# A change to a kernel

A Trainium2 kernel in Tile for eight cores. Each change is traced through the code before it is run; then its result is given, and at the end why.

## The inputs

From the reference program:

~~~python
D_MODEL = 2048
BATCH = 1
SEQ = 1024
DEPTH = 1
PLE_DIM = 256
D_MIX = D_MODEL
D_GLA = D_MIX // 2
D_SB = D_MIX - D_GLA
GLA_HEADS = 4
GLA_DK = (D_GLA // 2) // GLA_HEADS
GLA_DV = D_GLA // GLA_HEADS
GLA_GATE_RANK = 16
GLA_TAU = 16.0
GLA_CHUNK = 64
SB_HEADS = 8
SB_DH = D_SB // SB_HEADS
SB_BLOCK = 128
EPS = 1e-6
GLA_QK = GLA_HEADS * GLA_DK
SPLITS = [GLA_QK, GLA_QK, D_GLA, D_GLA, GLA_GATE_RANK, D_SB, D_SB, D_SB, D_SB]
D_IN = sum(SPLITS)
kernel_name = "hybrid_gla_stickbreaking_parallel_heads"
_drawn_inputs = setup_float32
def setup_float32(seed: int = 0) -> dict:
    key = jax.random.key(0)
    ks = jax.random.split(key, 12)
    f32 = jnp.float32
    x = jax.random.normal(ks[0], (BATCH, SEQ, D_MODEL), f32)
    p = jax.random.normal(ks[1], (DEPTH, BATCH, SEQ, PLE_DIM), f32)
    g_pre = 1.0 + 0.02 * jax.random.normal(ks[2], (DEPTH, D_MODEL), f32)
    w_in = jax.random.normal(ks[3], (DEPTH, D_MODEL, D_IN), f32) * D_MODEL ** -0.5
    w_a2 = jax.random.normal(ks[4], (DEPTH, GLA_GATE_RANK, GLA_QK), f32) * GLA_GATE_RANK ** -0.5
    b_a = 0.1 * jax.random.normal(ks[5], (DEPTH, GLA_QK), f32)
    g_gla_head = 1.0 + 0.02 * jax.random.normal(ks[6], (DEPTH, GLA_DV), f32)
    w_out = jax.random.normal(ks[7], (DEPTH, D_MIX, D_MODEL), f32) * D_MIX ** -0.5
    g_post = 1.0 + 0.02 * jax.random.normal(ks[8], (DEPTH, D_MODEL), f32)
    w_ple_gate = jax.random.normal(ks[9], (DEPTH, D_MODEL, D_MODEL), f32) * D_MODEL ** -0.5
    b_ple_gate = 0.02 * jax.random.normal(ks[10], (DEPTH, D_MODEL), f32)
    w_ple_proj = jax.random.normal(ks[11], (DEPTH, PLE_DIM, D_MODEL), f32) * PLE_DIM ** -0.5
    return {"x": x, "p": p, "g_pre": g_pre, "w_in": w_in, "w_a2": w_a2, "b_a": b_a,
            "g_gla_head": g_gla_head, "w_out": w_out, "g_post": g_post,
            "w_ple_gate": w_ple_gate, "b_ple_gate": b_ple_gate, "w_ple_proj": w_ple_proj}
def setup_float32(seed=0):
    import zlib
    import numpy as np
    out = dict(_drawn_inputs(seed))
    spreads = {}
    factors = {}
    for name, (base, spread) in spreads.items():
        noise = np.random.default_rng([zlib.crc32(name.encode()), seed]).standard_normal(out[name].shape)
        drawn = base * np.exp(spread * noise) if base else spread * noise
        out[name] = __import__('jax').numpy.asarray(drawn.astype(out[name].dtype))
    for name, factor in factors.items():
        out[name] = (out[name] * factor).astype(out[name].dtype)
    return out
def setup_inputs():
    return {k: jnp.asarray(v).astype(jnp.bfloat16) for k, v in setup_float32(0).items()}
~~~

## The kernel

This version passes the check below.

~~~python
import concourse.bass as bass
from concourse import mybir
from concourse.kernels.custom_comms.mesh import (
    tile_mesh_alltoall_device,
)
from concourse.libnrt import CoreAddress, get_dma_mask_from_physical, logical_to_physical_core_id
from contextlib import ExitStack
F32 = mybir.dt.float32
BF = mybir.dt.bfloat16
ACT = mybir.ActivationFunctionType
OP = mybir.AluOpType
GROUPS = [list(range(8))]
P = 128
EPS = 1e-6
KB = 1024
CL = 1e17
def input_shard_spec():
    return {
        "x": (None, ("core_a", "core_b", "hbm"), None),
        "p": (None, None, ("core_a", "core_b", "hbm"), None),
        "w_a2": (None, None, ("core_a", "core_b")),
        "b_a": (None, ("core_a", "core_b")),
        "g_gla_head": (None, "hbm"),
    }
def kernel(tc, ins, outs):
    with ExitStack() as es:
        build(tc, ins, outs, es)
def route(arm, dst):
    base = arm.logical - arm.logical % 8
    phys = logical_to_physical_core_id(base + dst, arm.node_id_4)
    to = CoreAddress.from_physical(phys)
    return to.pnc, to.rid, get_dma_mask_from_physical(arm.pa.phys % 128, phys % 128)
def route_in(arm, src, dst):
    base = arm.logical - arm.logical % 8
    a = logical_to_physical_core_id(base + src, arm.node_id_4)
    b = logical_to_physical_core_id(base + dst, arm.node_id_4)
    return get_dma_mask_from_physical(a % 128, b % 128)
class Filler:
    def __init__(self):
        self.q = []
    def add(self, g):
        self.q.append(g)
    def run(self, n):
        while n > 0 and self.q:
            try:
                next(self.q[0])
                n -= 1
            except StopIteration:
                self.q.pop(0)
    def drain(self):
        self.run(10 ** 9)
    def drain_first(self, k):
        left = len(self.q) - k
        while len(self.q) > max(left, 0):
            try:
                next(self.q[0])
            except StopIteration:
                self.q.pop(0)
def build(tc, ins, outs, es):
    nc = tc.nc
    x, p_in, w_in = ins["x"], ins["p"], ins["w_in"]
    out = outs[0]
    pid = nc.sync.partition_id()
    head = pid // 2
    const = es.enter_context(tc.tile_pool(name="const", bufs=1))
    big = es.enter_context(tc.tile_pool(name="big", bufs=1))
    att = es.enter_context(tc.tile_pool(name="att", bufs=1))
    work = es.enter_context(tc.tile_pool(name="work", bufs=2))
    mmp = es.enter_context(tc.tile_pool(name="mm", bufs=4, space=bass.MemoryType.PSUM))
    zzp = es.enter_context(tc.tile_pool(name="zz", bufs=2, space=bass.MemoryType.PSUM))
    trp = es.enter_context(tc.tile_pool(name="tr", bufs=1, space=bass.MemoryType.PSUM))
    pop = es.enter_context(tc.tile_pool(name="po", bufs=1, space=bass.MemoryType.PSUM))
    def mm(w=512, name="mm"):
        return mmp.tile([P, w], F32, name=name, tag="mm")
    wr = w_in[0].rearrange("(k p) c -> p k c", p=P)
    def wload(dst, off, k0=0, k1=16):
        nc.sync.dma_start(out=dst[:, k0:k1, :], in_=wr[:, k0:k1, bass.ds(off, dst.shape[-1])])
    wG = big.tile([P, 16, 128], BF, name="wG", offset=32 * KB)
    wsg = big.tile([P, 16, 128], BF, name="wsg", offset=36 * KB)
    wC = big.tile([P, 16, 128], BF, name="wC", offset=40 * KB)
    wqk = big.tile([P, 16, 256], BF, name="wqk", offset=44 * KB)
    wA = big.tile([P, 16, 128], BF, name="wA", offset=52 * KB)
    wB = big.tile([P, 16, 128], BF, name="wB", offset=56 * KB)
    xown = big.tile([P, 2048], BF, name="xown", offset=61 * KB)
    pieces = [(0, 2), (2, 2), (4, 4), (8, 4), (12, 4)]
    xs = [big.tile([P, nk, P], BF, name=f"xs{j}", offset=69 * KB + k0 * 256) for j, (k0, nk) in enumerate(pieces)]
    xq = [big.tile([P, 8, nk * P], BF, name=f"xq{j}", offset=2 * k0 * KB) for j, (k0, nk) in enumerate(pieces)]
    where = {k0 + i: (j, i) for j, (k0, nk) in enumerate(pieces) for i in range(nk)}
    nc.sync.dma_start(out=xown[:, 0:512], in_=x[0, :, 0:512])
    gprow = const.tile([16, P], BF, name="gprow")
    nc.scalar.dma_start(out=gprow[:], in_=ins["g_pre"][0].rearrange("(k p) -> k p", p=P))
    nc.scalar.dma_start(out=xown[:, 512:2048], in_=x[0, :, 512:2048])
    wlr = big.tile([P, 16, 16], BF, name="wlr", offset=115 * KB)
    wa2 = const.tile([16, P], BF, name="wa2")
    nc.scalar.dma_start(out=wa2[:], in_=ins["w_a2"][0])
    ba = const.tile([P, 1], BF, name="ba")
    nc.scalar.dma_start(out=ba[:], in_=ins["b_a"][0].rearrange("(p o) -> p o", o=1))
    def wpiece(k0, k1):
        wload(wG, head * P + (pid % 2) * 512, k0, k1)
        wload(wB, pid * P + 1024, k0, k1)
        wload(wA, pid * P + 5136, k0, k1)
    wpiece(0, 2)
    nc.sync.dma_start(out=wlr[:], in_=wr[:, :, 3072:3088])
    ident = const.tile([P, P], BF, name="ident")
    ones_pp = const.tile([P, P], BF, name="ones_pp")
    nc.gpsimd.memset(ones_pp[:], 1.0)
    zreg = nc.gpsimd.to_reg(0.0)
    nc.gpsimd.affine_select(ident[:], ones_pp[:], [[-1, P]], OP.is_equal, zreg, base=0, channel_multiplier=1)
    mhalf = const.tile([P, 4], F32, name="mhalf")
    nc.gpsimd.memset(mhalf[:], -0.5)
    onesf = big.tile([P, P], F32, name="onesf", offset=112 * KB)
    nc.gpsimd.memset(onesf[:], 1.0)
    pen0 = work.tile([P, P], BF, name="pen0", bufs=1)
    nc.gpsimd.memset(pen0[:], -1e30)
    pen = const.tile([P, P], BF, name="pen")
    nc.gpsimd.affine_select(pen[:], pen0[:], [[1, P]], OP.is_ge, zreg, base=0, channel_multiplier=-1)
    keep = const.tile([P, P], BF, name="keep")
    nc.gpsimd.affine_select(keep[:], ones_pp[:], [[1, P]], OP.is_ge, zreg, base=0, channel_multiplier=-1)
    zeros = const.tile([P, 1], BF, name="zeros")
    nc.gpsimd.memset(zeros[:], 0.0)
    cmask = const.tile([P, 4, P], BF, name="cmask")
    nc.gpsimd.memset(cmask[:], 1.0)
    nc.gpsimd.memset(cmask[:, :, 0:1], 0.0)
    S = att.tile([P, 8, P], BF, name="S")
    nc.gpsimd.memset(S[:], 0.0)
    vsb = att.tile([P, 8, P], BF, name="vsb")
    vg = att.tile([P, 8, P], BF, name="vg")
    gateg = att.tile([P, 8, P], BF, name="gateg")
    scale = float(128 ** -0.5)
    def pow_rstd(dst, ssq, n, width, name):
        r = work.tile([P, width], F32, name=name)
        nc.vector.tensor_scalar(r[:], ssq, 1.0 / n, EPS, OP.mult, OP.add)
        nc.gpsimd.tensor_tensor(dst, r[:], mhalf[:, 0:width], OP.pow)
    es.enter_context(tc.manual_schedule(engines={mybir.EngineType.PE, mybir.EngineType.SP}))
    warm = mm(512, "warm")
    def keep_warm(n):
        for _ in range(n):
            nc.tensor.matmul(warm[:].rearrange("p (r t) -> p r t", r=4), ones_pp[:], ones_pp[:].unsqueeze(1).broadcast_to([P, 4, P]), start=True, stop=True)
    keep_warm(3)
    gT = trp.tile([P, 16], BF, name="gTp", tag="tr")
    nc.tensor.transpose(gT[:], gprow[:], ident[0:16, 0:16])
    gpre = const.tile([P, 16], BF, name="gpre")
    sx = work.tile([P, 2], F32, name="sx")
    junk = big.tile([P, 2048], BF, name="junk", offset=117 * KB)
    rrs = big.tile([P, 129], F32, name="rrs", offset=113 * KB)
    rra = att.tile([P, 8, 129], F32, name="rra")
    lro = big.tile([16, P], BF, name="lro", offset=114 * KB)
    lrT = big.tile([16, 8, P], BF, name="lrT", offset=145 * KB)
    lrp = []
    cb = ExitStack()
    cc = cb.enter_context(tc.collective(replica_groups=GROUPS, shared_outs=[t[:] for t in xq] + [rra[:], lrT[:]], sems=7))
    mb = ExitStack()
    mb.enter_context(tc.manual_schedule(engines={mybir.EngineType.Activation, mybir.EngineType.DVE, mybir.EngineType.Pool}))
    gate_t = const.tile([1, 8], BF, name="gate_t")
    def x_send(j):
        cc.remote_dma_broadcast_einops(xq[j][:], xs[j][:].rearrange("p k t -> p (k t)"), remote_sem=cc.sems[j], repeat="R p f -> S p R f")
    for j, (k0, nk) in enumerate(pieces):
        tp = (zzp, zzp, trp, pop, zzp)[j].tile([P, nk, P], BF, name="tp", tag=("zz", "zz", "tr", "po", "zz")[j])
        for k in range(nk):
            nc.tensor.transpose(tp[:, k, :], xown[:, (k0 + k) * P:(k0 + k + 1) * P], ident[:])
        if j == 0:
            nc.vector.tensor_copy(gpre[:], gT[:])
        nc.vector.tensor_tensor(xs[j][:], tp[:], gpre[:, k0:k0 + nk].unsqueeze(2).broadcast_to([P, nk, P]), OP.mult)
        if j < 3:
            x_send(j)
        if j in (0, 2):
            nc.sync.dma_start(out=gate_t[0:1, 2 * j:2 * j + 2], in_=xs[j][0:1, 0, 0:2])
            wpiece(2 + j, 4 + 2 * j)
    nc.scalar.activation(junk[:, 0:512], xown[:, 0:512], ACT.Square, accum_out=sx[:, 0:1])
    nc.scalar.activation(junk[:, 512:2048], xown[:, 512:2048], ACT.Square, accum_out=sx[:, 1:2])
    sx1 = work.tile([P, 1], F32, name="sx1")
    nc.vector.reduce_sum(sx1[:], sx[:], axis=mybir.AxisListType.X)
    pow_rstd(rrs[:, 128:129], sx1[:], 2048, 1, "pre")
    for j in range(3):
        cc.wait_inc(cc.sems[j], 16, acquire=[xq[j][:]])
    def lr_mm(a, b):
        if not lrp:
            lrp.append(trp.tile([16, P], F32, name="lrp", tag="tr"))
        for k in range(a, b):
            j, kk = where[k]
            nc.tensor.matmul(lrp[0][:], wlr[:, k, :], xs[j][:, kk, :], start=(k == 0), stop=(k == 15))
    def row_scale():
        dg = big.tile([P, P], F32, name="dg", offset=116 * KB)
        nc.vector.tensor_scalar(dg[:], ident[:], rrs[:, 128:129], None, OP.mult)
        rr_ps = pop.tile([P, P], F32, name="rr", tag="po")
        nc.tensor.matmul(rr_ps[:], onesf[:], dg[:], start=True, stop=True)
        nc.vector.tensor_copy(rrs[:, 0:128], rr_ps[:])
        nc.vector.tensor_tensor(lro[:], lrp[0][:], rrs[0:16, 0:128], OP.mult)
        cc.remote_dma_broadcast_einops(rra[:], rrs[:], remote_sem=cc.sems[5], repeat="R p f -> S p R f")
        cc.remote_dma_broadcast_einops(lrT[:], lro[:], remote_sem=cc.sems[6], repeat="R p f -> S p R f")
        x_send(3)
        x_send(4)
        nc.sync.dma_start(out=gate_t[0:1, 6:8], in_=lro[0:1, 0:2])
        wpiece(8, 12)
        wpiece(12, 16)
        for j in range(3, 5):
            cc.wait_inc(cc.sems[j], 16, acquire=[xq[j][:]])
        cc.wait_inc(cc.sems[5], 16, acquire=[rra[:]])
        cc.wait_inc(cc.sems[6], 16, acquire=[lrT[:]])
    def xl(i, k):
        j, kk = where[k]
        return xq[j][:, i, kk * P:(kk + 1) * P]
    def xr(n, k):
        j, kk = where[k]
        return xq[j][:, 4 * n:4 * n + 4, kk * P:(kk + 1) * P]
    def projN(wt, i, width):
        ps = mm(width, "psN")
        for k in range(16):
            nc.tensor.matmul(ps[:], xl(i, k), wt[:, k, :], start=(k == 0), stop=(k == 15))
        return ps
    def genT(wt, c0, n, evac):
        ps = mm(512, "psT")
        for k in range(16):
            nc.tensor.matmul(ps[:].rearrange("p (r t) -> p r t", r=4), wt[:, k, c0:c0 + P], xr(n, k), start=(k == 0), stop=(k == 15))
            if k % 4 == 3 and k < 15:
                yield
        evac(ps, slice(n * 512, (n + 1) * 512))
        yield
    def allof(g):
        for _ in g:
            pass
    qT = big.tile([P, 1024], BF, name="qT", offset=147 * KB)
    kT = big.tile([P, 1024], BF, name="kT", offset=149 * KB)
    sgT = big.tile([P, 1024], BF, name="sgT", offset=137 * KB)
    mine = big.tile([P, 1024], BF, name="mine", offset=143 * KB)
    gqk = big.tile([P, 2, 1024], BF, name="gqk", offset=157 * KB)
    def ev_q(ps, sl):
        nc.scalar.copy(qT[:, sl], ps[:])
    def rows(sl):
        return rra[:, sl.start // P:sl.stop // P, 0:128]
    def t4(ap):
        return ap.rearrange("p (r t) -> p r t", r=4)
    def cols(h):
        return rra[:, 4 * h:4 * h + 4, 128:129].broadcast_to([P, 4, P])
    def ev_k(ps, sl):
        nc.vector.tensor_tensor(t4(kT[:, sl]), t4(ps[:]), rows(sl), OP.mult)
    def ev_sg(ps, sl):
        u = work.tile([P, 512], BF, name="usg", tag="h1")
        nc.vector.tensor_tensor(t4(u[:]), t4(ps[:]), rows(sl), OP.mult)
        sg = work.tile([P, 512], BF, name="sgs", tag="h2", bufs=1)
        nc.scalar.activation(sg[:], u[:], ACT.Sigmoid)
        nc.vector.tensor_tensor(sgT[:, sl], u[:], sg[:], OP.mult)
    ba32 = const.tile([P, 1], F32, name="ba32")
    nc.vector.tensor_copy(ba32[:], ba[:])
    IT = 1.0 / 16.0
    B = big.tile([P, 8, P], F32, name="B", offset=139 * KB)
    dec = att.tile([P, 8, 1], F32, name="dec")
    ei = att.tile([P, 8, P], BF, name="ei")
    e0 = att.tile([P, 8, P], BF, name="e0")
    eq = att.tile([P, 8, P], BF, name="eq")
    ek = [att.tile([P, 8, (s + 1) * 32], BF, name=f"ek{s}") for s in range(4)]
    def g2(w, name):
        return big.tile([P, 4, w], F32, name=name, tag="g2", bufs=10, offset=109 * KB)
    def decay_a(n):
        cs = slice(n * 4, (n + 1) * 4)
        pa = trp.tile([P, 512], F32, name="pa", tag="tr")
        nc.tensor.matmul(pa[:], wa2[:], lrT[:, cs, :].rearrange("p c t -> p (c t)"), start=True, stop=True)
        a1, a2 = g2(P, "a1"), g2(P, "a2")
        f1, f2 = (t[:].rearrange("p c t -> p (c t)") for t in (a1, a2))
        nc.scalar.activation(f2, pa[:], ACT.Abs, bias=ba32[:, 0:1])
        nc.vector.tensor_scalar(f1, pa[:], ba32[:, 0:1], 0.0, OP.add, OP.min)
        nc.scalar.activation(f2, f2, ACT.Exp, scale=-1.0)
        nc.scalar.activation(f2, f2, ACT.Ln, bias=1.0)
        nc.vector.tensor_tensor(f1, f1, f2, OP.subtract)
        nc.vector.tensor_tensor_scan(B[:, cs, :].rearrange("p c t -> p (c t)"), cmask[:].rearrange("p c t -> p (c t)"), f1, 0.0, OP.mult, OP.add)
    def decay_b(n):
        cs = slice(n * 4, (n + 1) * 4)
        Bn = B[:, cs, :]
        nc.scalar.activation(dec[:, cs, :], Bn[:, :, P - 1:P], ACT.Exp, scale=IT)
        nc.scalar.activation(ei[:, cs, :], Bn, ACT.Exp, scale=IT)
        d0 = g2(P, "d0")
        eng = nc.vector if n == 0 else nc.gpsimd
        eng.tensor_tensor(d0[:], Bn[:, :, P - 1:P].broadcast_to([P, 4, P]), Bn, OP.subtract)
        nc.scalar.activation(e0[:, cs, :], d0[:], ACT.Exp, scale=IT)
        dq = g2(P, "dq")
        for s in range(4):
            ref = Bn[:, :, s * 32 + 15:s * 32 + 16].broadcast_to([P, 4, 32])
            nc.vector.tensor_tensor(dq[:, :, s * 32:(s + 1) * 32], Bn[:, :, s * 32:(s + 1) * 32], ref, OP.subtract)
        nc.scalar.activation(eq[:, cs, :], dq[:], ACT.Exp, scale=IT)
        nc.vector.tensor_scalar(eq[:, cs, :], eq[:, cs, :], CL, None, OP.min)
        for s in range(4):
            wdt = (s + 1) * 32
            ref = Bn[:, :, s * 32 + 15:s * 32 + 16].broadcast_to([P, 4, wdt])
            dk = g2(wdt, "dk")
            eng.tensor_tensor(dk[:], ref, Bn[:, :, 0:wdt], OP.subtract)
            e = ek[s][:, cs, :]
            nc.scalar.activation(e, dk[:], ACT.Exp, scale=IT)
            nc.vector.tensor_scalar(e[:, :, s * 32:wdt], e[:, :, s * 32:wdt], CL, None, OP.min)
    pT = const.tile([P, 2, P], BF, name="pT")
    def p_trans():
        tp = trp.tile([P, 2, P], BF, name="tpp", tag="tr")
        for k in range(2):
            nc.tensor.transpose(tp[:, k, :], pin[:, k * P:(k + 1) * P], ident[:])
        nc.scalar.copy(pT[:], tp[:])
    nc.scalar.preload_act_table_set("natural_log_exp_and_others")
    rsp = const.tile([P, 8, 1], F32, name="rsp")
    rsn = const.tile([P, 8, 1], F32, name="rsn")
    psA = [mm(512, f"psA{h}") for h in range(2)]
    psG = [mm(512, f"psG{h}") for h in range(2)]
    psB = [zzp.tile([P, 512], F32, name="psB", tag="zz") for _ in range(2)]
    def stream(k):
        st, sp = k == 0, k == 15
        for n in range(2):
            nc.tensor.matmul(psG[n][:].rearrange("p (r t) -> p r t", r=4), wG[:, k, :], xr(n, k), start=st, stop=sp)
        for w_, ps in ((wB, psB), (wA, psA)):
            for i in range(8):
                nc.tensor.matmul(ps[i // 4][:, (i % 4) * P:(i % 4 + 1) * P], xl(i, k), w_[:, k, :], start=(st and i % 4 == 0), stop=sp, skip_group_check=True)
    lr_mm(0, 4)
    stream(0)
    lr_mm(4, 16)
    row_scale()
    mb.close()
    cb.close()
    wload(wqk[:, :, 0:128], pid * P + 3088)
    wload(wqk[:, :, 128:256], pid * P + 4112)
    wload(wsg, pid * P + 6160)
    wload(wC, pid * P + 2048)
    ghead = const.tile([P, P], BF, name="ghead")
    nc.sync.dma_start(out=ghead[:], in_=ins["g_gla_head"][0:1, :].broadcast_to([P, P]))
    pin = const.tile([P, 256], BF, name="pin")
    nc.sync.dma_start(out=pin[:], in_=p_in[0, 0])
    bple = const.tile([4, 512], BF, name="bple")
    nc.sync.dma_start(out=bple[:], in_=ins["b_ple_gate"][0].rearrange("(n c) -> n c", n=4))
    wple = big.tile([P, 2, 2048], BF, name="wple", offset=65 * KB)
    nc.sync.dma_start(out=wple[:], in_=ins["w_ple_proj"][0].rearrange("(k p) c -> p k c", p=P))
    wov = ins["w_out"][0].rearrange("(k p) c -> p k c", p=P)
    wos = [big.tile([P, 2048], BF, name=f"wos{k}", offset=(77 + 4 * k) * KB) for k in range(8)]
    for k in range(8):
        nc.sync.dma_start(out=wos[k][:], in_=wov[:, 8 + k, :])
    with tc.collective(replica_groups=GROUPS, shared_outs=[gqk[:]], sems=1, stream="gqk") as cc:
        for k in range(1, 16):
            stream(k)
            if k == 6:
                decay_a(0)
            if k == 8:
                decay_a(1)
                decay_b(0)
                decay_b(1)
                nc.vector.tensor_scalar(rsp[:], rra[:, :, 128:129], scale, None, OP.mult)
                nc.vector.tensor_scalar(rsn[:], rra[:, :, 128:129], -scale, None, OP.mult)
        for n in range(2):
            nc.vector.tensor_tensor(t4(mine[:, n * 512:(n + 1) * 512]), t4(psG[n][:]), rra[:, 4 * n:4 * n + 4, 0:128], OP.mult)
        for h in range(2):
            nc.vector.tensor_tensor(vsb[:, 4 * h:4 * h + 4, :], t4(psA[h][:]), cols(h), OP.mult)
        for h in range(2):
            nc.vector.tensor_tensor(vg[:, 4 * h:4 * h + 4, :], t4(psB[h][:]), cols(h), OP.mult)
        gq = genT(wqk, 0, 0, ev_q)
        next(gq)
        p_trans()
        for arm in tc.SwitchCoreId([mybir.EngineType.Pool], n=512):
            me = arm.logical % 8
            par = me % 2
            pnc, rid, mask = route(arm, me ^ 1)
            cc.remote_dma(gqk[:, par, :], mine[:], remote_sem=cc.sems[0], pid=pnc, routing_id=rid, dma_engine_mask=mask)
            nc.gpsimd.tensor_copy(gqk[:, par, :], mine[:])
            cc.wait_inc(cc.sems[0], bin(route_in(arm, me ^ 1, me)).count("1"), acquire=[gqk[:, 1 - par, :]])
    allof(gq)
    allof(genT(wqk, 128, 0, ev_k))
    def genC(h):
        ps = mm(512, "psC")
        p4 = ps[:].rearrange("p (i d) -> p i d", i=4)
        for i in range(4):
            for k in range(16):
                nc.tensor.matmul(p4[:, i, :], xl(4 * h + i, k), wC[:, k, :], start=(k == 0), stop=(k == 15))
            if i < 3:
                yield
        u = work.tile([P, 4, P], BF, name="uc", bufs=1)
        nc.vector.tensor_tensor(u[:], p4, cols(h), OP.mult)
        sg = work.tile([P, 4, P], BF, name="sgc", tag="h2", bufs=1)
        nc.scalar.activation(sg[:], u[:], ACT.Sigmoid)
        nc.vector.tensor_tensor(u[:], u[:], ghead[:].unsqueeze(1).broadcast_to([P, 4, P]), OP.mult)
        nc.vector.tensor_tensor(gateg[:, 4 * h:4 * h + 4, :], u[:], sg[:], OP.mult)
        yield
    pws = []
    def p_proj():
        pw = big.tile([P, 2048], BF, name="pw", offset=157 * KB)
        pws.append(pw)
        for n in range(4):
            ps = (trp, pop, zzp, zzp)[n].tile([P, 512], F32, name="pw_ps", tag=("tr", "po", "zz", "zz")[n])
            for k in range(2):
                nc.tensor.matmul(ps[:], pT[:, k, :], wple[:, k, n * 512:(n + 1) * 512], start=(k == 0), stop=(k == 1))
            nc.scalar.copy(pw[:, n * 512:(n + 1) * 512], ps[:])
    osb = big.tile([P, 8, P], BF, name="osb", offset=135 * KB)
    ws, kaps = {}, {}
    def sb_z(i):
        n = (i + 1) * P
        lq = qT[:, i * P:(i + 1) * P]
        kap = big.tile([P, 1024], F32, name="kap", tag="f4", bufs=2, offset=109 * KB)
        beta = big.tile([P, 1024], BF, name="beta", tag="b2", bufs=2, offset=117 * KB)
        for b in range(0, n, 512):
            e = min(n, b + 512)
            z = zzp.tile([P, 512], F32, name="z", tag="zz")
            last = e == n
            nc.tensor.matmul(z[:, 0:e - b], lq, kT[:, b:e], start=True, stop=not last, skip_group_check=True)
            if last:
                nc.tensor.matmul(z[:, n - P - b:n - b], ident[:], pen[:], start=False, stop=True, skip_group_check=True)
            nc.scalar.activation(kap[:, b:e], z[:, 0:e - b], ACT.Sigmoid, scale=rsn[:, i, :])
            nc.scalar.activation(beta[:, b:e], z[:, 0:e - b], ACT.Sigmoid, scale=rsp[:, i, :])
        R = big.tile([P, 1026], BF, name="R", tag="R", offset=125 * KB)
        nc.gpsimd.memset(R[:, n + 1:n + 2], 1.0)
        nc.vector.tensor_tensor_scan(R[:, 1:n + 1][:, ::-1], kap[:, 0:n][:, ::-1], zeros[:, 0:1].broadcast_to([P, n]), 1.0, OP.mult, OP.add)
        w = big.tile([P, 1024], BF, name="w", tag=f"w{i % 2}", offset=(128 if i % 2 else 155) * KB)
        nc.vector.tensor_tensor(w[:, 0:n], beta[:, 0:n], R[:, 2:n + 2], OP.mult)
        ws[i] = w
    wTs = {}
    def sb_t(i):
        w = ws.pop(i)
        tp = trp.tile([P, 8, P], BF, name="tpw", tag="tr")
        for j in range(i + 1):
            nc.tensor.transpose(tp[:, j, :], w[:, j * P:(j + 1) * P], ident[:])
        wT = big.tile([P, 8, P], BF, name="wT", tag="c2", bufs=2, offset=121 * KB)
        nc.scalar.copy(wT[:, 0:i + 1, :], tp[:, 0:i + 1, :])
        wTs[i] = wT
    def sb_pv(i):
        wT = wTs.pop(i)
        po = pop.tile([P, P], F32, name="po", tag="po")
        for j in range(i + 1):
            nc.tensor.matmul(po[:], vsb[:, j, :], wT[:, j, :], start=(j == 0), stop=(j == i))
        if i in (2, 3, 6, 7):
            nc.scalar.copy(osb[:, i, :], po[:])
        else:
            nc.vector.tensor_tensor(osb[:, i, :], po[:], sgT[:, i * P:(i + 1) * P], OP.mult)
    q3 = gqk[:, 0, :].rearrange("p (c t) -> p c t", c=8)
    k3 = gqk[:, 1, :].rearrange("p (c t) -> p c t", c=8)
    ksT = att.tile([P, 8, P], BF, name="ksT")
    stb = big.tile([P, 8, P], BF, name="stb", offset=132 * KB + 512)
    def gla_mults():
        nc.vector.tensor_tensor(e0[:], k3, e0[:], OP.mult)
        nc.vector.tensor_tensor(eq[:], q3, eq[:], OP.mult)
        for s in range(4):
            wdt = (s + 1) * 32
            nc.vector.tensor_tensor(ek[s][:], k3[:, :, 0:wdt], ek[s][:], OP.mult)
        nc.vector.tensor_tensor(ei[:], q3, ei[:], OP.mult)
    def gla_gen():
        tp = trp.tile([P, 8, P], BF, name="tpk", tag="tr")
        for c in range(8):
            nc.tensor.transpose(tp[:, c, :], e0[:, c, :], ident[:])
        nc.scalar.copy(ksT[:], tp[:])
        yield
        stp = None
        for c in range(7):
            if c % 4 == 0:
                pk = mm(512, "pk")
                for d in range(c, min(c + 4, 7)):
                    nc.tensor.matmul(pk[:, (d % 4) * P:(d % 4 + 1) * P], ksT[:, d, :], vg[:, d, :], start=True, stop=True)
            pkc = pk[:, (c % 4) * P:(c % 4 + 1) * P]
            stc = work.tile([P, P], F32, name="stc", bufs=3)
            if c == 0:
                nc.vector.tensor_copy(stc[:], pkc)
            else:
                nc.vector.scalar_tensor_tensor(stc[:], stp[:], dec[:, c, 0:1], pkc, OP.mult, OP.add)
            nc.gpsimd.tensor_copy(stb[:, c, :], stc[:])
            stp = stc
            if c == 3:
                yield
        yield
        for hh in range(2):
            S_ps = mm(512, "S_ps")[:].rearrange("p (c j) -> p c j", c=4)
            cs = slice(hh * 4, hh * 4 + 4)
            for s in range(4):
                wdt = (s + 1) * 32
                for c in range(4):
                    cc = hh * 4 + c
                    nc.tensor.matmul(S_ps[0:wdt, c, s * 32:wdt], ek[s][:, cc, :], eq[:, cc, s * 32:wdt], start=True, stop=True)
            for s in range(4):
                wdt = (s + 1) * 32
                if s:
                    nc.scalar.copy(S[0:s * 32, cs, s * 32:wdt], S_ps[0:s * 32, :, s * 32:wdt])
                nc.vector.tensor_tensor(S[s * 32:wdt, cs, s * 32:wdt], S_ps[s * 32:wdt, :, s * 32:wdt],
                                        keep[s * 32:wdt, s * 32:wdt].unsqueeze(1).broadcast_to([32, 4, 32]), OP.mult)
            yield
        yield from gla_out()
    og = big.tile([P, 8, 130], BF, name="og", offset=130 * KB)
    ssg = work.tile([P, 8, 1], F32, name="ssg", bufs=1)
    def gla_out():
        for hh in range(2):
            cs = slice(hh * 4, hh * 4 + 4)
            po = mm(512, "pog") if hh == 0 else pop.tile([P, 512], F32, name="pog1", tag="po")
            po = po[:].rearrange("p (c j) -> p c j", c=4)
            for c4 in range(4):
                c = hh * 4 + c4
                nc.tensor.matmul(po[:, c4, :], S[:, c, :], vg[:, c, :], start=True, stop=(c == 0))
                if c:
                    nc.tensor.matmul(po[:, c4, :], ei[:, c, :], stb[:, c - 1, :], start=False, stop=True)
            for c4 in range(4):
                c = hh * 4 + c4
                junk2 = work.tile([P, P], BF, name="junk2")
                if c4 < 3:
                    nc.scalar.activation(junk2[:], po[:, c4, :], ACT.Square, scale=scale, accum_out=ssg[:, c, :])
                else:
                    t = work.tile([P, P], BF, name="junk3", bufs=1)
                    nc.vector.tensor_scalar(t[:], po[:, c4, :], scale, None, OP.mult)
                    nc.vector.scalar_tensor_tensor(junk2[:], t[:], 1.0, t[:], OP.mult, OP.mult, accum_out=ssg[:, c, :])
            nc.vector.scalar_tensor_tensor(og[:, cs, 0:128], po, scale, gateg[:, cs, :], OP.mult, OP.mult)
            nc.vector.tensor_copy(og[:, cs, 128:129], ssg[:, cs, :])
            nc.vector.tensor_tensor(og[:, cs, 129:130], ssg[:, cs, :], og[:, cs, 128:129], OP.subtract)
            yield
    rsb = att.tile([P, 8, P], BF, name="rsb")
    rg = att.tile([P, 8, 130], BF, name="rg")
    wog = [None] * 8
    gof = [44, 48, 52, 56, 73, 151, 147, 32]
    def load_wog(*ks):
        for k in ks:
            wog[k] = big.tile([P, 2048], BF, name=f"wog{k}", offset=gof[k] * KB)
            nc.sync.dma_start(out=wog[k][:], in_=wov[:, k, :])
    wgv = ins["w_ple_gate"][0].rearrange("(k p) c -> p k c", p=P)
    wgs = [None] * 16
    def load_wg(k, off):
        wgs[k] = big.tile([P, 2048], BF, name=f"wg{k}", offset=off)
        nc.sync.dma_start(out=wgs[k][:], in_=wgv[:, k, :])
    load_wog(4, 5, 2, 3, 7)
    load_wg(0, 139 * KB)
    load_wg(1, 143 * KB)
    gla_mults()
    F = Filler()
    F.add(genT(wqk, 0, 1, ev_q))
    F.add(genT(wqk, 128, 1, ev_k))
    for n in range(2):
        F.add(genT(wsg, 0, n, ev_sg))
    for h in range(2):
        F.add(genC(h))
    G = gla_gen()
    plan = ("z3 f2 g z2 f2 t3 f2 g v3 t2 f2 k v2 z7 f2 g z6 f2 t7 f1 z5 f1 g v7 t6 f1 z4 f1 v6 t5 f1 m g v5 t4 f1 z1 f1 v4 z0 t1 f1 v1 g t0 f1 v0")
    for ev in plan.split():
        op, n = ev[0], int(ev[1:] or 0)
        if op == "z":
            sb_z(n)
            if n == 0:
                load_wog(6)
        elif op == "t":
            sb_t(n)
        elif op == "v":
            sb_pv(n)
        elif op == "f":
            F.run(n)
        elif op == "g":
            next(G, None)
        elif op == "k":
            load_wog(0, 1)
        elif op == "m":
            load_wg(2, 36 * KB)
            for c in (2, 6):
                of = osb[:, c:c + 2, :].rearrange("p c t -> p (c t)")
                nc.vector.tensor_tensor(of, of, sgT[:, c * P:(c + 2) * P], OP.mult)
    tile_mesh_alltoall_device(tc, rsb[:], osb[:], replica_groups=GROUPS)
    gpost = big.tile([P, 2048], BF, name="gpost", offset=135 * KB)
    nc.sync.dma_start(out=gpost[:], in_=ins["g_post"][0:1, :].broadcast_to([P, 2048]))
    F.drain()
    load_wg(3, 40 * KB)
    for _ in G:
        pass
    tile_mesh_alltoall_device(tc, rg[:], og[:], replica_groups=GROUPS)
    load_wg(4, 130 * KB + 512)
    for k in range(8):
        load_wg(5 + k, 4 * k * KB)
    for k in range(3):
        load_wg(13 + k, (109 + 4 * k) * KB)
    gTt = att.tile([P, 8, P], BF, name="gTt")
    mix = [mm(512, f"mix{n}") for n in range(4)]
    def mixS(k):
        for n in range(4):
            nc.tensor.matmul(mix[n][:], rsb[:, k, :], wos[k][:, n * 512:(n + 1) * 512], start=(k == 0), stop=False)
    for k in range(7):
        mixS(k)
    sq = work.tile([P, 4], F32, name="sq4")
    nc.vector.reduce_sum(sq[:], rg[:, :, 128:130].rearrange("p (h two) o -> p h two o", two=2), axis=mybir.AxisListType.XY)
    rh = work.tile([P, 4], F32, name="rh")
    pow_rstd(rh[:], sq[:], 256, 4, "hd")
    diag = work.tile([P, 4, P], BF, name="diag", bufs=1)
    for h in range(4):
        nc.vector.tensor_scalar(diag[:, h, :], ident[:], rh[:, h:h + 1], None, OP.mult)
    for h in range(2):
        tg = zzp.tile([P, 4, P], F32, name="tg", tag="zz")
        for k in range(4):
            kk = h * 4 + k
            nc.tensor.matmul(tg[:, k, :], rg[:, kk, 0:128], diag[:, kk // 2, :], start=True, stop=True)
        if h == 0:
            nc.vector.tensor_copy(gTt[:, 0:4, :], tg[:])
        else:
            nc.scalar.copy(gTt[:, 4:8, :], tg[:])
    mixS(7)
    s4 = work.tile([P, 4], F32, name="s4")
    tms = []
    for n in range(4):
        sl = slice(n * 512, (n + 1) * 512)
        for k in range(8):
            nc.tensor.matmul(mix[n][:], gTt[:, k, :], wog[k][:, sl], start=False, stop=(k == 7))
        jk = work.tile([P, 512], BF, name="jk", tag="h2", bufs=1)
        nc.scalar.activation(jk[:], mix[n][:], ACT.Square, accum_out=s4[:, n:n + 1])
        tm = big.tile([P, 512], F32, name=f"tm{n}", offset=(113 + 8 + 2 * n) * KB)
        nc.vector.tensor_tensor(tm[:], mix[n][:], gpost[:, sl], OP.mult)
        tms.append(tm)
    p_proj()
    s1 = work.tile([P, 1], F32, name="s1")
    nc.vector.reduce_sum(s1[:], s4[:], axis=mybir.AxisListType.X)
    rp = work.tile([P, 1], F32, name="rp")
    pow_rstd(rp[:], s1[:], 2048, 1, "post")
    h_sb = big.tile([P, 2048], BF, name="h_sb", offset=44 * KB)
    hT = big.tile([P, 16, P], BF, name="hT", offset=48 * KB)
    every = big.tile([P, 8, 2048], BF, name="every", offset=77 * KB)
    y = every[:, 0, :]
    spans = [(0, 512), (512, 512), (1024, 448), (1472, 320), (1792, 256)]
    ga = [mm(w, f"ga{n}") for n, (c0, w) in enumerate(spans) if n < 4]
    def gate_bias(n):
        c0, w = spans[n]
        c = c0
        while c < c0 + w:
            e = min(c0 + w, (c // 512 + 1) * 512)
            b = c // 512
            nc.tensor.matmul(ga[n][:, c - c0:e - c0], ident[0:4, b:b + 1].broadcast_to([4, P]), bple[:, c - b * 512:e - b * 512],
                             start=(c == c0), stop=False, skip_group_check=True)
            c = e
    def gate_mm(n, k):
        c0, w = spans[n]
        nc.tensor.matmul(ga[n][:], hT[:, k, :], wgs[k][:, c0:c0 + w], start=False, stop=(k == 15), skip_group_check=True)
    def gate_out(n):
        c0, w = spans[n]
        sl = slice(c0, c0 + w)
        sgm = work.tile([P, w], BF, name="sgm", tag="h1")
        nc.scalar.activation(sgm[:], ga[n][:], ACT.Sigmoid)
        t2 = work.tile([P, w], BF, name="t2", tag="t2")
        nc.vector.tensor_tensor(t2[:], sgm[:], pws[0][:, sl], OP.mult)
        nc.vector.tensor_tensor(y[:, sl], t2[:], h_sb[:, sl], OP.add)
    def h_chunk(n):
        sl = slice(n * 512, (n + 1) * 512)
        nc.vector.scalar_tensor_tensor(h_sb[:, sl], tms[n][:], rp[:, 0:1], xown[:, sl], OP.mult, OP.add)
        tp = zzp.tile([P, 4, P], BF, name="tph", tag="zz")
        for k in range(4):
            nc.tensor.transpose(tp[:, k, :], h_sb[:, n * 512 + k * P:n * 512 + (k + 1) * P], ident[:])
        nc.scalar.copy(hT[:, n * 4:(n + 1) * 4, :], tp[:])
    ov = out[0].rearrange("(r p) f -> p r f", p=P)
    with tc.collective(replica_groups=GROUPS, shared_outs=[every[:, 1:8, :]], sems=5) as cc:
        for n in range(4):
            gate_bias(n)
        h_chunk(0)
        h_chunk(1)
        for k in range(4):
            gate_mm(0, k)
        h_chunk(2)
        for k in range(4, 8):
            gate_mm(0, k)
        h_chunk(3)
        for k in range(8, 16):
            gate_mm(0, k)
        gate_out(0)
        for n in range(1, 5):
            if n == 4:
                ga.append(zzp.tile([P, spans[4][1]], F32, name="ga4", tag="zz"))
                gate_bias(4)
            for k in range(16):
                gate_mm(n, k)
            gate_out(n)
        for arm in tc.SwitchCoreId([mybir.EngineType.Pool, mybir.EngineType.SP], n=512):
            me = arm.logical % 8
            if not me:
                cc.wait_entry_barrier(synchronizes=[every[:, 1:8, :]])
            got = sum(bin(route_in(arm, r, 0)).count("1") for r in range(1, 8))
            for n, (c0, w) in enumerate(spans):
                sl = slice(c0, c0 + w)
                if me:
                    pnc, rid, mask = route(arm, 0)
                    cc.remote_dma(every[:, me, sl], y[:, sl], remote_sem=cc.sems[n], pid=pnc, routing_id=rid, dma_engine_mask=mask)
                else:
                    cc.wait_inc(cc.sems[n], got, acquire=[every[:, 1:8, sl]])
                    nc.sync.dma_start(out=ov[:, :, sl], in_=every[:, :, sl])
~~~

## The check

Each version is built for the chip and then run in the instruction-level simulator with its race detector on. The run must end, and the outputs must be finite and agree with the reference within bounds. A version can fail by a data race, a semaphore race, a deadlock, NaN or inf, wrong values, a read of memory that it has not written, or a refusal by the build. The simulator fills memory that was never written with NaN and refuses most reads of bytes that still belong to an earlier tile. Tile gives a tile its slot at its first write; tiles of one tag take their slots in the order in which the code first writes them, while other ready work may be reordered; a deadlock over slots is found when the kernel is built. The race detector takes semaphore waits and drains, with what follows from them, as order. Queue order serves between TensorE's matmuls and transposes, except in the row-tile case below; on another engine it does not order a compute instruction's write after an earlier compute instruction's read, whatever the distance. It also counts as data races, when nothing orders them, two engines on one PSUM bank and 32-partition quadrant, reads included; two matmuls from different row tiles of one tiling mode into one bank and quadrant; and two Pool instructions in which different Q7 cores both read or both write the same 16 partitions, the cores being counted from each operand's start partition. A wait on an engine's compute instruction covers its earlier compute instructions. Most reads of SBUF or PSUM bytes last written under another tensor's name are refused, padding included.

## Change 1, to the kernel above

~~~diff
--- before.py
+++ after.py
@@ -80,27 +80,24 @@
     wC = big.tile([P, 16, 128], BF, name="wC", offset=40 * KB)
     wqk = big.tile([P, 16, 256], BF, name="wqk", offset=44 * KB)
     wA = big.tile([P, 16, 128], BF, name="wA", offset=52 * KB)
-    wB = big.tile([P, 16, 128], BF, name="wB", offset=56 * KB)
+    wB = big.tile([P, 16, 144], BF, name="wB", offset=56 * KB)
     xown = big.tile([P, 2048], BF, name="xown", offset=61 * KB)
     pieces = [(0, 2), (2, 2), (4, 4), (8, 4), (12, 4)]
     xs = [big.tile([P, nk, P], BF, name=f"xs{j}", offset=69 * KB + k0 * 256) for j, (k0, nk) in enumerate(pieces)]
     xq = [big.tile([P, 8, nk * P], BF, name=f"xq{j}", offset=2 * k0 * KB) for j, (k0, nk) in enumerate(pieces)]
     where = {k0 + i: (j, i) for j, (k0, nk) in enumerate(pieces) for i in range(nk)}
     nc.sync.dma_start(out=xown[:, 0:512], in_=x[0, :, 0:512])
+    nc.sync.dma_start(out=xown[:, 512:2048], in_=x[0, :, 512:2048])
     gprow = const.tile([16, P], BF, name="gprow")
     nc.scalar.dma_start(out=gprow[:], in_=ins["g_pre"][0].rearrange("(k p) -> k p", p=P))
-    nc.scalar.dma_start(out=xown[:, 512:2048], in_=x[0, :, 512:2048])
-    wlr = big.tile([P, 16, 16], BF, name="wlr", offset=115 * KB)
-    wa2 = const.tile([16, P], BF, name="wa2")
-    nc.scalar.dma_start(out=wa2[:], in_=ins["w_a2"][0])
-    ba = const.tile([P, 1], BF, name="ba")
-    nc.scalar.dma_start(out=ba[:], in_=ins["b_a"][0].rearrange("(p o) -> p o", o=1))
     def wpiece(k0, k1):
         wload(wG, head * P + (pid % 2) * 512, k0, k1)
-        wload(wB, pid * P + 1024, k0, k1)
+        wload(wB[:, :, 0:128], pid * P + 1024, k0, k1)
+        nc.sync.dma_start(out=wB[:, k0:k1, 128:144], in_=wr[:, k0:k1, 3072:3088])
         wload(wA, pid * P + 5136, k0, k1)
     wpiece(0, 2)
-    nc.sync.dma_start(out=wlr[:], in_=wr[:, :, 3072:3088])
+    wa2 = const.tile([16, P], BF, name="wa2")
+    ba = const.tile([P, 1], BF, name="ba")
     ident = const.tile([P, P], BF, name="ident")
     ones_pp = const.tile([P, P], BF, name="ones_pp")
     nc.gpsimd.memset(ones_pp[:], 1.0)
@@ -144,11 +141,10 @@
     junk = big.tile([P, 2048], BF, name="junk", offset=117 * KB)
     rrs = big.tile([P, 129], F32, name="rrs", offset=113 * KB)
     rra = att.tile([P, 8, 129], F32, name="rra")
-    lro = big.tile([16, P], BF, name="lro", offset=114 * KB)
-    lrT = big.tile([16, 8, P], BF, name="lrT", offset=145 * KB)
-    lrp = []
+    lrT = big.tile([16, 1024], BF, name="lrT", offset=145 * KB)
+    lr = att.tile([P, 8, 16], BF, name="lr")
     cb = ExitStack()
-    cc = cb.enter_context(tc.collective(replica_groups=GROUPS, shared_outs=[t[:] for t in xq] + [rra[:], lrT[:]], sems=7))
+    cc = cb.enter_context(tc.collective(replica_groups=GROUPS, shared_outs=[t[:] for t in xq] + [rra[:]], sems=6))
     mb = ExitStack()
     mb.enter_context(tc.manual_schedule(engines={mybir.EngineType.Activation, mybir.EngineType.DVE, mybir.EngineType.Pool}))
     gate_t = const.tile([1, 8], BF, name="gate_t")
@@ -161,42 +157,35 @@
         if j == 0:
             nc.vector.tensor_copy(gpre[:], gT[:])
         nc.vector.tensor_tensor(xs[j][:], tp[:], gpre[:, k0:k0 + nk].unsqueeze(2).broadcast_to([P, nk, P]), OP.mult)
-        if j < 3:
+        if j < 4:
             x_send(j)
-        if j in (0, 2):
-            nc.sync.dma_start(out=gate_t[0:1, 2 * j:2 * j + 2], in_=xs[j][0:1, 0, 0:2])
-            wpiece(2 + j, 4 + 2 * j)
+        if j == 1:
+            nc.sync.dma_start(out=gate_t[0:1, 0:2], in_=xs[1][0:1, 0, 0:2])
+            wpiece(2, 4)
+        if j == 3:
+            nc.sync.dma_start(out=gate_t[0:1, 2:4], in_=xs[3][0:1, 0, 0:2])
+            wpiece(4, 8)
+            wpiece(8, 12)
+    keep_warm(8)
     nc.scalar.activation(junk[:, 0:512], xown[:, 0:512], ACT.Square, accum_out=sx[:, 0:1])
     nc.scalar.activation(junk[:, 512:2048], xown[:, 512:2048], ACT.Square, accum_out=sx[:, 1:2])
     sx1 = work.tile([P, 1], F32, name="sx1")
     nc.vector.reduce_sum(sx1[:], sx[:], axis=mybir.AxisListType.X)
     pow_rstd(rrs[:, 128:129], sx1[:], 2048, 1, "pre")
+    dg = big.tile([P, P], F32, name="dg", offset=116 * KB)
+    nc.vector.tensor_scalar(dg[:], ident[:], rrs[:, 128:129], None, OP.mult)
     for j in range(3):
         cc.wait_inc(cc.sems[j], 16, acquire=[xq[j][:]])
-    def lr_mm(a, b):
-        if not lrp:
-            lrp.append(trp.tile([16, P], F32, name="lrp", tag="tr"))
-        for k in range(a, b):
-            j, kk = where[k]
-            nc.tensor.matmul(lrp[0][:], wlr[:, k, :], xs[j][:, kk, :], start=(k == 0), stop=(k == 15))
+    x_send(4)
+    wpiece(12, 16)
     def row_scale():
-        dg = big.tile([P, P], F32, name="dg", offset=116 * KB)
-        nc.vector.tensor_scalar(dg[:], ident[:], rrs[:, 128:129], None, OP.mult)
-        rr_ps = pop.tile([P, P], F32, name="rr", tag="po")
+        rr_ps = trp.tile([P, P], F32, name="rr", tag="tr")
         nc.tensor.matmul(rr_ps[:], onesf[:], dg[:], start=True, stop=True)
         nc.vector.tensor_copy(rrs[:, 0:128], rr_ps[:])
-        nc.vector.tensor_tensor(lro[:], lrp[0][:], rrs[0:16, 0:128], OP.mult)
         cc.remote_dma_broadcast_einops(rra[:], rrs[:], remote_sem=cc.sems[5], repeat="R p f -> S p R f")
-        cc.remote_dma_broadcast_einops(lrT[:], lro[:], remote_sem=cc.sems[6], repeat="R p f -> S p R f")
-        x_send(3)
-        x_send(4)
-        nc.sync.dma_start(out=gate_t[0:1, 6:8], in_=lro[0:1, 0:2])
-        wpiece(8, 12)
-        wpiece(12, 16)
         for j in range(3, 5):
             cc.wait_inc(cc.sems[j], 16, acquire=[xq[j][:]])
         cc.wait_inc(cc.sems[5], 16, acquire=[rra[:]])
-        cc.wait_inc(cc.sems[6], 16, acquire=[lrT[:]])
     def xl(i, k):
         j, kk = where[k]
         return xq[j][:, i, kk * P:(kk + 1) * P]
@@ -251,10 +240,20 @@
     ek = [att.tile([P, 8, (s + 1) * 32], BF, name=f"ek{s}") for s in range(4)]
     def g2(w, name):
         return big.tile([P, 4, w], F32, name=name, tag="g2", bufs=10, offset=109 * KB)
+    def decay_tl(n):
+        tl = (trp if n == 0 else zzp).tile([16, 512], BF, name="tl", tag=("tr", "zz")[n])
+        sl = slice(n * 512, (n + 1) * 512)
+        for i in range(4):
+            nc.tensor.transpose(tl[:, i * P:(i + 1) * P], lr[:, n * 4 + i, :], ident[:])
+        if n == 0:
+            nc.vector.tensor_copy(lrT[:, sl], tl[:])
+        else:
+            nc.scalar.copy(lrT[:, sl], tl[:])
     def decay_a(n):
+        sl = slice(n * 512, (n + 1) * 512)
         cs = slice(n * 4, (n + 1) * 4)
-        pa = trp.tile([P, 512], F32, name="pa", tag="tr")
-        nc.tensor.matmul(pa[:], wa2[:], lrT[:, cs, :].rearrange("p c t -> p (c t)"), start=True, stop=True)
+        pa = mm(512, "pa")
+        nc.tensor.matmul(pa[:], wa2[:], lrT[:, sl], start=True, stop=True)
         a1, a2 = g2(P, "a1"), g2(P, "a2")
         f1, f2 = (t[:].rearrange("p c t -> p (c t)") for t in (a1, a2))
         nc.scalar.activation(f2, pa[:], ACT.Abs, bias=ba32[:, 0:1])
@@ -297,28 +296,31 @@
     rsn = const.tile([P, 8, 1], F32, name="rsn")
     psA = [mm(512, f"psA{h}") for h in range(2)]
     psG = [mm(512, f"psG{h}") for h in range(2)]
-    psB = [zzp.tile([P, 512], F32, name="psB", tag="zz") for _ in range(2)]
+    psB = [zzp.tile([P, 3, 144], F32, name="psB", tag="zz") for _ in range(2)] + [pop.tile([P, 3, 144], F32, name="psB2", tag="po")]
     def stream(k):
         st, sp = k == 0, k == 15
         for n in range(2):
             nc.tensor.matmul(psG[n][:].rearrange("p (r t) -> p r t", r=4), wG[:, k, :], xr(n, k), start=st, stop=sp)
-        for w_, ps in ((wB, psB), (wA, psA)):
-            for i in range(8):
-                nc.tensor.matmul(ps[i // 4][:, (i % 4) * P:(i % 4 + 1) * P], xl(i, k), w_[:, k, :], start=(st and i % 4 == 0), stop=sp, skip_group_check=True)
-    lr_mm(0, 4)
+        for i in range(8):
+            nc.tensor.matmul(psB[i // 3][:, i % 3, :], xl(i, k), wB[:, k, :], start=(st and i % 3 == 0), stop=sp, skip_group_check=True)
+        for i in range(8):
+            nc.tensor.matmul(psA[i // 4][:, (i % 4) * P:(i % 4 + 1) * P], xl(i, k), wA[:, k, :], start=(st and i % 4 == 0), stop=sp, skip_group_check=True)
     stream(0)
-    lr_mm(4, 16)
+    stream(1)
+    stream(2)
     row_scale()
     mb.close()
     cb.close()
+    nc.sync.dma_start(out=wa2[:], in_=ins["w_a2"][0])
+    nc.sync.dma_start(out=ba[:], in_=ins["b_a"][0].rearrange("(p o) -> p o", o=1))
+    pin = const.tile([P, 256], BF, name="pin")
+    nc.sync.dma_start(out=pin[:], in_=p_in[0, 0])
     wload(wqk[:, :, 0:128], pid * P + 3088)
     wload(wqk[:, :, 128:256], pid * P + 4112)
     wload(wsg, pid * P + 6160)
     wload(wC, pid * P + 2048)
     ghead = const.tile([P, P], BF, name="ghead")
     nc.sync.dma_start(out=ghead[:], in_=ins["g_gla_head"][0:1, :].broadcast_to([P, P]))
-    pin = const.tile([P, 256], BF, name="pin")
-    nc.sync.dma_start(out=pin[:], in_=p_in[0, 0])
     bple = const.tile([4, 512], BF, name="bple")
     nc.sync.dma_start(out=bple[:], in_=ins["b_ple_gate"][0].rearrange("(n c) -> n c", n=4))
     wple = big.tile([P, 2, 2048], BF, name="wple", offset=65 * KB)
@@ -328,25 +330,30 @@
     for k in range(8):
         nc.sync.dma_start(out=wos[k][:], in_=wov[:, 8 + k, :])
     with tc.collective(replica_groups=GROUPS, shared_outs=[gqk[:]], sems=1, stream="gqk") as cc:
-        for k in range(1, 16):
+        for k in range(3, 16):
             stream(k)
-            if k == 6:
-                decay_a(0)
-            if k == 8:
-                decay_a(1)
-                decay_b(0)
-                decay_b(1)
-                nc.vector.tensor_scalar(rsp[:], rra[:, :, 128:129], scale, None, OP.mult)
-                nc.vector.tensor_scalar(rsn[:], rra[:, :, 128:129], -scale, None, OP.mult)
+        for b in range(3):
+            c = min(3, 8 - 3 * b)
+            nc.vector.tensor_tensor(lr[:, 3 * b:3 * b + c, :], psB[b][:, 0:c, 128:144], rra[:, 3 * b:3 * b + c, 128:129].broadcast_to([P, c, 16]), OP.mult)
         for n in range(2):
             nc.vector.tensor_tensor(t4(mine[:, n * 512:(n + 1) * 512]), t4(psG[n][:]), rra[:, 4 * n:4 * n + 4, 0:128], OP.mult)
+        for b in range(3):
+            for c in range(min(3, 8 - 3 * b)):
+                nc.scalar.mul(vg[:, 3 * b + c, :], psB[b][:, c, 0:128], rra[:, 3 * b + c, 128:129])
+        gq = genT(wqk, 0, 0, ev_q)
+        next(gq)
+        decay_tl(0)
+        decay_tl(1)
+        next(gq)
+        decay_a(0)
+        decay_a(1)
+        p_trans()
+        decay_b(0)
+        decay_b(1)
         for h in range(2):
             nc.vector.tensor_tensor(vsb[:, 4 * h:4 * h + 4, :], t4(psA[h][:]), cols(h), OP.mult)
-        for h in range(2):
-            nc.vector.tensor_tensor(vg[:, 4 * h:4 * h + 4, :], t4(psB[h][:]), cols(h), OP.mult)
-        gq = genT(wqk, 0, 0, ev_q)
-        next(gq)
-        p_trans()
+        nc.vector.tensor_scalar(rsp[:], rra[:, :, 128:129], scale, None, OP.mult)
+        nc.vector.tensor_scalar(rsn[:], rra[:, :, 128:129], -scale, None, OP.mult)
         for arm in tc.SwitchCoreId([mybir.EngineType.Pool], n=512):
             me = arm.logical % 8
             par = me % 2
@@ -356,6 +363,8 @@
             cc.wait_inc(cc.sems[0], bin(route_in(arm, me ^ 1, me)).count("1"), acquire=[gqk[:, 1 - par, :]])
     allof(gq)
     allof(genT(wqk, 128, 0, ev_k))
+    allof(genT(wqk, 0, 1, ev_q))
+    allof(genT(wqk, 128, 1, ev_k))
     def genC(h):
         ps = mm(512, "psC")
         p4 = ps[:].rearrange("p (i d) -> p i d", i=4)
@@ -416,7 +425,7 @@
         po = pop.tile([P, P], F32, name="po", tag="po")
         for j in range(i + 1):
             nc.tensor.matmul(po[:], vsb[:, j, :], wT[:, j, :], start=(j == 0), stop=(j == i))
-        if i in (2, 3, 6, 7):
+        if i >= 6:
             nc.scalar.copy(osb[:, i, :], po[:])
         else:
             nc.vector.tensor_tensor(osb[:, i, :], po[:], sgT[:, i * P:(i + 1) * P], OP.mult)
@@ -511,16 +520,15 @@
     load_wog(4, 5, 2, 3, 7)
     load_wg(0, 139 * KB)
     load_wg(1, 143 * KB)
+    load_wog(0, 1)
     gla_mults()
     F = Filler()
-    F.add(genT(wqk, 0, 1, ev_q))
-    F.add(genT(wqk, 128, 1, ev_k))
     for n in range(2):
         F.add(genT(wsg, 0, n, ev_sg))
     for h in range(2):
         F.add(genC(h))
     G = gla_gen()
-    plan = ("z3 f2 g z2 f2 t3 f2 g v3 t2 f2 k v2 z7 f2 g z6 f2 t7 f1 z5 f1 g v7 t6 f1 z4 f1 v6 t5 f1 m g v5 t4 f1 z1 f1 v4 z0 t1 f1 v1 g t0 f1 v0")
+    plan = ("z7 f2 z6 f2 t7 f1 z5 f1 v7 t6 f1 g z4 f1 v6 t5 f1 g z3 v5 m t4 f1 g z2 f1 v4 t3 g z1 f1 v3 g t2 z0 f1 v2 t1 g v1 t0 f1 v0")
     for ev in plan.split():
         op, n = ev[0], int(ev[1:] or 0)
         if op == "z":
@@ -539,7 +547,7 @@
             load_wog(0, 1)
         elif op == "m":
             load_wg(2, 36 * KB)
-            for c in (2, 6):
+            for c in (6,):
                 of = osb[:, c:c + 2, :].rearrange("p c t -> p (c t)")
                 nc.vector.tensor_tensor(of, of, sgT[:, c * P:(c + 2) * P], OP.mult)
     tile_mesh_alltoall_device(tc, rsb[:], osb[:], replica_groups=GROUPS)
~~~

### Trace

1. The hunks in order.
 - Weights: `wB` grows to `[P, 16, 144]` at 56 KB. The rest of `xown` moves to the SP queue. `wlr` goes, and its columns 3072:3088 are loaded into `wB[:, k0:k1, 128:144]`. The `wa2` and `ba` tiles stay declared, but both of their DMAs leave this place.
 - Exchange: `lro` and `lrp` go. `lrT` becomes a local `[16, 1024]` and a new `lr` is `[P, 8, 16]` BF. The collective has 6 semaphores, without `lrT`.
 - Sends: `x_send` runs for j < 4 in the loop, and `x_send(4)` comes after the waits on sems 0-2. `wpiece` calls move, `keep_warm(8)` is added, `dg` moves out of `row_scale`, and `rr` goes to tag "tr".
 - Decay: `decay_tl` is new (tags "tr" and "zz"), and `pa` moves to tag "mm".
 - Stream: `psB` becomes three `[P, 3, 144]` tiles (zz, zz, po). Streams 0-2 run before `row_scale`.
 - The `wa2`, `ba` and `pin` DMAs stand after `cb.close()`.
 - Evacuations and decays follow the stream loop. genT for the second half moves out of the filler.
 - `sb_pv`, the plan, the "m" event and `load_wog(0, 1)` change.

2. `wB` space: 16·144·2 = 4608 bytes from 56 KB, ending at 60.5 KB, below `xown` at 61 KB. `wog3` later lies at 56-60 KB, inside it, after the last stream. `wload(wB[:, :, 0:128], …)` takes `dst.shape[-1]` = 128, so the width is right. `wpiece` ranges are (0,2), (2,4), (4,8), (8,12), (12,16): all 16 k are covered, in the new columns too. This closes.

3. `psB` banks: 3·144·4 = 1728 bytes, inside a 2048-byte bank. At k = 0, `start` holds for i = 0, 3, 6, the first matmul in each bank. For i = 1, 2 it is false, so bits just cleared make the matmul overwrite; the Trainium skill's PSUM page states this idiom as valid for disjoint columns. At k = 8 all add. At k = 15 i = 7 goes to bank 2, columns 144:288. The third part of `psB[2]` is never written; does anything read it? `c = min(3, 8 - 3 * b)` gives 2 for b = 2, so no.

4. Slots of "zz": tp for j = 0, 1, 4, then two `psB`, then `tl` for n = 1. The last needs a `psB` tile freed by the `lr` multiply and the three `scalar.mul` into `vg`, which stand earlier and need finished streams and the `rra` column. "po": tp j = 3, then `psB2`; `rr` no longer competes. "tr": gTp, tp j = 2, rr, tl(0), tpp, each freed by a copy that stands before the next writer. No cycle is seen.

5. Slots of "mm": `warm`, psG0, psG1, psA0, psA1. `keep_warm(8)` comes before `stream(0)`, so `warm` is free by then. Afterwards psT and pa(0) take the slots that `mine` frees. Can pa(1) hang on psA, whose `vsb` multiply is written after `decay_b`? pa(0) is freed by its own Abs and `tensor_scalar`; and DVE is not manually scheduled after `mb.close()`, so `vsb` can also run as ready work. This closes.

6. The `lr` path: PSUM columns 128:144 times the `rra` column into `lr`, on DVE with one PSUM input. `nc.tensor.transpose(tl[:, i * P:(i + 1) * P], lr[:, n * 4 + i, :], ident[:])` gives `[16, 128]` BF. The copies write `lrT[:, 0:512]` and `lrT[:, 512:1024]`, and `decay_a(n)` reads the matching half. `lrT` is 2 KB at 145 KB, between `mine` (143-145) and `qT` (147). This closes.

7. Semaphores: sems 0-4 carry the `xq` pieces and sem 5 carries `rra`; each is waited once for 16 with its own acquire. The uses of sem 6 are gone with the tile. No index exceeds 5.

8. Moved loads: who writes each before its first read?
 - `pin`: the DMA is after `cb.close()`, and `p_trans()` runs inside the later "gqk" block, so order holds.
 - `wa2`: first read in `decay_a(0)`, also in that block, so order holds.
 - `ba`: the declaration `ba = const.tile([P, 1], BF, name="ba")` stands early. The DMA `nc.sync.dma_start(out=ba[:], in_=ins["b_a"][0].rearrange("(p o) -> p o", o=1))` stands after `mb.close()` and `cb.close()`. Who reads it? Not `decay_a`, which uses `ba32`. The unchanged line `nc.vector.tensor_copy(ba32[:], ba[:])` stands at top level, between `ev_sg` and `IT = 1.0 / 16.0`, not within a function.

9. Does any hunk move that copy? The hunks around it end at `xl` and resume at `def decay_tl` after `g2`; the copy lies in neither. So it is traced before `stream(0)`, `row_scale()` and the DMA of `ba`. Dependencies follow program order, so the read gets no wait on the later DMA; the DMA instead becomes a write after that read. DVE is also under the manual schedule of `mb` at this point, so the copy keeps its place. Before the change the early `nc.scalar.dma_start` of `ba` stood ahead of it. Now no write to `ba` precedes its read on any schedule.

10. Consequence: at that copy `ba` has never been written, nor had a first write to give it a slot. If bytes were read they would be NaN, and `ba32` feeds the bias of Abs and the add in `decay_a`, hence every decay. The unwritten read is met first.

11. Remaining places. The plan runs z7 first; both halves of `qT` and `kT` are now made before it. Before "m" the f counts are 2+2+1+1+1+1+1 = 9, above the 8 trips of the two `wsg` generators, so `load_wg(2, 36 * KB)` and the `sgT` readings come after. "m" multiplies only c = 6, matching `if i >= 6`, and v7 and v6 precede it. `load_wog(0, 1)` covers `wqk`, whose four genT calls are complete. z0 is still the last z, so `load_wog(6)` over `qT` stands.

12. Weighing: the rest closes. The certain fault is the copy of `ba` into `ba32` ahead of the only write to `ba`. The expected first failure is a refused read of memory never written; a less likely form is the builder stopping over a tile that has no slot at that read.

Verdict before the run: it reads memory that it has not written, or goes out of bounds (chance of passing: 4 in 100).

### Result

The version read memory that it had not written, or went out of bounds.

~~~text
concourse.bass_interp.WorkerFailure: Worker process crashed during simulation: 1 (exit code 1), 3 (exit code 1), 4 (exit code 1), 6 (exit code 1), 7 (exit code 1), 8 (exit code 1)
Worker 1 raised RuntimeError: Attempt to read data for sbuf tensor ba_146 (id: 25) accessed memory that's uninitialized
(The other workers' errors are in this exception's `raised`, and on stderr.)
~~~

## Trying a fix

Steps 8 to 10 found this fault: tensor `ba_146` is `ba`, read by the top-level copy into `ba32` ahead of its only DMA, now behind `cb.close()`. The repair keeps the late load and sets the copy directly after it; `wa2` and `pin` have no early reader.

~~~diff
--- before.py
+++ after.py
@@ -231,5 +231,4 @@
         nc.vector.tensor_tensor(sgT[:, sl], u[:], sg[:], OP.mult)
     ba32 = const.tile([P, 1], F32, name="ba32")
-    nc.vector.tensor_copy(ba32[:], ba[:])
     IT = 1.0 / 16.0
     B = big.tile([P, 8, P], F32, name="B", offset=139 * KB)
@@ -314,4 +313,5 @@
     nc.sync.dma_start(out=wa2[:], in_=ins["w_a2"][0])
     nc.sync.dma_start(out=ba[:], in_=ins["b_a"][0].rearrange("(p o) -> p o", o=1))
+    nc.vector.tensor_copy(ba32[:], ba[:])
     pin = const.tile([P, 256], BF, name="pin")
     nc.sync.dma_start(out=pin[:], in_=p_in[0, 0])
~~~

The copy now follows the write to `ba` in program order, so it waits for that DMA, and `decay_a`, the only reader of `ba32`, comes later. No tile, slot or byte is added. DVE has left the manual schedule of `mb` there, so the wait pins no order. The remaining risk is a fault hidden so far in the streams, the `tl` and `pa` slots or the new plan; their counts close on recounting. Chance of passing: 86 in 100.

The patched version passed the check.

The run confirms that the copy into `ba32`, traced after the DMA of `ba`, reads loaded bytes, and that the slots and the new plan hold in the build and the simulator; the patched version was not run on a chip. The patch cures the fault with the one wait that the data needs. It gives up no part of the change: the load stays late. The other hunks were tested only together.

## Why change 1 failed

Dependencies follow the order in which the code issues instructions: a read gets no wait on a write traced after it, and that write waits for the read instead. Before the change, `nc.scalar.dma_start(out=ba[:], ...)` stood ahead of the copy.

A chip would be harmed: by the code, `ba32` would take whatever bytes lay there, so the decays would be wrong unless those bytes happened to hold `b_a` (not run on a chip).

The trace in hindsight. The verdict before the run was right, and so was its cause. Steps 8 and 9 decided it and hold. The message confirms the refused read and removes step 12's doubt about the builder stopping first.

Recounted and holding: 4608 bytes for `wB`, 1728 bytes per `psB` tile, f counts of 9 before "m". One wording in step 4 is false: the `tp` tile of j = 2 is freed by the `OP.mult` into `xs[2]`, not by a copy. Its conclusion stands, since that multiply also comes before the next writer of the tag. Steps 4 and 5, on slots, are borne out by the patched version, which keeps those lines and was built and run without a deadlock.

To carry over. When a load is moved later, find every unchanged reader of its tile, including one-line copies such as `ba32` between function definitions, and check that the load still stands ahead of them.
